# A change to a kernel

A Trainium2 kernel in raw Bass. Each change is traced through the code before it is run; then its result is given, and at the end why.

## The inputs

From the reference program:

~~~python
D_MODEL = 1024
BATCH = 1
SEQ = 512
DEPTH = 2
DEC_BATCH = 8
DEC_SEQ = 8
PAST_LEN = 4096
PAGE_SIZE = 128
D_MIX = D_MODEL
D_CONV = D_MIX // 4
CONV_WIDTH = 31
N_GDN_HEADS = 4
GDN_HEAD_DIM = D_MIX // (2 * N_GDN_HEADS)
D_GDN = N_GDN_HEADS * GDN_HEAD_DIM
GDN_CONV = 4
GDN_CHUNK = 64
D_LRU = D_MIX - D_CONV - D_GDN
N_LRU_BLOCKS = 4
LRU_BLOCK = D_LRU // N_LRU_BLOCKS
LRU_CONV = 4
LRU_C = 8.0
D_FF = 2816
N_EXPERTS = 8
TOP_K = 2
D_FF_EXPERT = 1408
MOE_BLOCK = 128
N_DENSE_LAYERS = (DEPTH + 1) // 2
N_MOE_LAYERS = DEPTH // 2
EPS = 1e-6
IN_SIZES = (D_CONV, D_CONV, 3 * D_GDN, D_GDN, N_GDN_HEADS, N_GDN_HEADS, D_LRU, D_LRU)
D_IN = sum(IN_SIZES)
kernel_name = 'hybrid_conv_gdn_rglru_adaln_step'
~~~

The reference program's inputs, by name, type and shape:

~~~text
x_prompt: float32 [1, 512, 1024]
x_sample: float32 [8, 8, 1024]
c_prompt: float32 [1, 1024]
c_sample: float32 [8, 1024]
state_conv_a: float32 [2, 8, 30, 256]
state_conv_qkv: float32 [2, 8, 3, 1536]
state_delta: float32 [2, 8, 4, 128, 128]
state_conv_lru: float32 [2, 8, 3, 256]
state_lru: float32 [2, 8, 256]
w_ada: float32 [2, 1024, 6144]
b_ada: float32 [2, 6144]
norm1: float32 [2, 1024]
norm2: float32 [2, 1024]
w_in: float32 [2, 1024, 3080]
w_out: float32 [2, 1024, 1024]
conv_a_w: float32 [2, 31, 256]
conv_a_b: float32 [2, 256]
ln_a_g: float32 [2, 256]
ln_a_b: float32 [2, 256]
conv_qkv_w: float32 [2, 4, 1536]
gdn_a_log: float32 [2, 4]
gdn_dt_bias: float32 [2, 4]
gdn_norm: float32 [2, 128]
conv_lru_w: float32 [2, 4, 256]
conv_lru_b: float32 [2, 256]
lru_w_a: float32 [2, 4, 64, 64]
lru_b_a: float32 [2, 256]
lru_w_i: float32 [2, 4, 64, 64]
lru_b_i: float32 [2, 256]
lru_lambda: float32 [2, 256]
lru_norm: float32 [2, 256]
ffn_wg: float32 [1, 1024, 2816]
ffn_wu: float32 [1, 1024, 2816]
ffn_wd: float32 [1, 2816, 1024]
router_w: float32 [1, 1024, 8]
router_b: float32 [1, 8]
moe_wg: float32 [1, 8, 1024, 1408]
moe_wu: float32 [1, 8, 1024, 1408]
moe_wd: float32 [1, 8, 1408, 1024]
final_norm: float32 [1024]
~~~

## The kernel

This version passes the check below. Parts that the changes do not touch are left out, as marked.

~~~python
from contextlib import ExitStack
import concourse.bass as bass
from concourse import mybir
F32 = mybir.dt.float32
U32 = mybir.dt.uint32
F32R = mybir.dt.float32r
ALU = mybir.AluOpType
ACT = mybir.ActivationFunctionType
AX_X = mybir.AxisListType.X
P = 128
L = 2
TP = 512
# ... lines 13 to 15 left out
T = TP + TS
HN = T // 2
# ... lines 18 to 22 left out
M_IN = 24
# ... lines 24 to 26 left out
H = 4
# ... lines 28 to 30 left out
RING = 4
SLOT = FE * P
WK = KD * P
# ... lines 34 to 42 left out
ROUNDS = max(-(-min(T, 2 * T // (r + 1)) // CAPS[r]) for r in range(NE))
# ... lines 44 to 50 left out
CW = WQ - 1 + TP + NB * (WQ - 1 + NS)
SO = WQ - 1 + TP
CA = WA - 1 + TP + NB * (WA - 1 + NS)
AO = WA - 1 + TP
A_VAL, A_GATE, LRU_X, LRU_G, QKV, ZT = 0, 2, 4, 6, 8, 20
# ... lines 56 to 61 stand in the diff
PC = {}
_n = 0
# ... lines 64 to 72 left out
AG = 4
ADA_WITH, ADA_MID = (2, 1), (5, 0)
IN_ROUNDS = M_CONV // 4
ADA_FIRST = L * M_ADA // AG - sum(ADA_WITH) * IN_ROUNDS - sum(ADA_MID)
ADA_BATCH = (0, ADA_FIRST, ADA_FIRST + ADA_WITH[0] * IN_ROUNDS, L * M_ADA // AG - ADA_WITH[1] * IN_ROUNDS, L * M_ADA // AG)
# ... lines 78 to 81 left out
FILL, TILE = {}, {}
# ... lines 83 to 87 left out
        FILL[_s, _l], TILE[_s, _l] = _f, _t
# ... lines 89 to 91 left out
def build(nc, io):
    ctx = ExitStack()
    with ctx:
        sb = lambda name, shape, dt=F32: ctx.enter_context(nc.sbuf_tensor(name, shape, dt))
        sem = lambda name: ctx.enter_context(nc.semaphore(name))
        xT = sb("xT", [P, KD, T])
        hT = sb("hT", [P, KD, T])
        ring_f = sb("ring", [P, RING3 * SLOT])
# ... lines 100 to 102 left out
        CO = sb("CO", [P, C_END])
# ... lines 104 to 137 left out
        with ExitStack() as mixers:
            mixer_sb = lambda name, shape: mixers.enter_context(nc.sbuf_tensor(name, shape, F32))
            PJ = mixer_sb("PJ", [P, M_IN * CW])
            UA = mixer_sb("UA", [P, 2, CA])
            QC = mixer_sb("QC", [P, 12, T])
            XA = mixer_sb("XA", [P, 2, T])
            XL = mixer_sb("XL", [P, 2, T])
# ... lines 145 to 167 left out
        PB = [ctx.enter_context(nc.psum_tensor(f"PB{i}", [P, 512], F32)) for i in range(8)]
        ROW = [PB[7 - b][:, 0:P] for b in range(2)]
        MID_ROW = [PB[2 - 2 * b][:, 0:P] for b in range(2)]
        PM, PS = [PB[0], PB[2]], [PB[1], PB[3]]
# ... lines 172 to 174 left out
        ring = ring_f[:, 0:RING * WK].rearrange("p (s c) -> p s c", s=RING)
# ... lines 176 to 182 left out
        work0 = QKV * CW
        def wk(i, n=1):
            return PJ[:, work0 + i * 512:work0 + (i + n) * 512]
        w4 = lambda i: wk(i).rearrange("p (h c) -> p h c", h=H)
        diag_g, diag_b = [PJ[:, i * 512:(i + 1) * 512].rearrange("p (h c) -> p h c", h=H) for i in range(2)]
        heads = lambda ap: ap.rearrange("p (h c) -> p h c", h=H)
        pjs = lambda i: PJ[:, i * 512:(i + 1) * 512]
        uaf, xaf, xlf = [t[:].rearrange("p c t -> p (c t)") for t in (UA, XA, XL)]
        OC, SQO, DDS = [heads(pjs(2)), heads(pjs(3)), heads(RS[:, 0:512])], heads(pjs(4)), heads(pjs(4))
# ... lines 192 to 195 left out
        KDEC = [heads(a) for a in (wk(0), xlf[:, 0:512], pjs(7))]
        VB = [heads(a) for a in (wk(1), xlf[:, 512:1024], pjs(8))]
# ... lines 198 to 208 stand in the diff
        SCAN = (4, 0, 1, 2, 3)
        WITH_STATE = (4, 1, 2, 3)
        SCALED_Q = (1, 4, 2, 3)
        NORMED = (0, 1, 4, 2, 3)
        GROUPS = ((0, 1, 4), (2, 3))
        buf = lambda n: 2 if n == 4 else n % 2
        prep = lambda l, n: NCH * l + PREP.index(n) + 1
        scan = lambda l, n: NCH * l + SCAN.index(n) + 1
        stated = lambda l, n: 4 * l + WITH_STATE.index(n) + 1
        qscaled = lambda l, n: 4 * l + SCALED_Q.index(n) + 1
        normed = lambda l, n: NCH * l + NORMED.index(n) + 1
        lw = lambda i: PJ[:, work0 + i * 2 * T:work0 + (i + 1) * 2 * T].rearrange("p (c t) -> p c t", c=2)
# ... lines 221 to 235 stand in the diff
            sm_mask sm_pe sm_upd small_exp small_exp2 small_ready sp_exp sq_ready sq_used
            st_done st_pe states_in t_done t_pe tr_evac um_ready vn_copied vn_pe vt_pe w3_used
            w_used wh_ready wl_ready x_ready xg_high xg_in xg_pe xg_ready xs_in xs_filled y_ready ya_ready yb_ready yc_pe yc_ready yc_sq yc_sqrt
            ye_ready ye_stored""".split()
        S = {n: sem(n) for n in names}
# ... lines 241 to 252 left out
        def slot_of(f0, s):
            return (f0 + s) % RING
        def wait_landed(eng, f0, s, j):
            eng.wait_ge(landed[(f0 + s) % RING], (j + ((f0 + s) // RING + 1)) * 16)
# ... lines 257 to 263 left out
        def _(sp):
# ... lines 265 to 280 left out
            for l in range(L):
                f0 = FILL["in", l]
# ... lines 283 to 294 left out
                last = 0 if ADA_MID[l] else 1
# ... lines 296 to 343 left out
            sp.wait_ge(S["y_ready"], KD)
            sp.dma_start(io["y"], hT[:]).then_inc(S["out_done"], 16)
# ... lines 346 to 360 stand in the diff
                for i in range(AG):
                    rows = slice(i * P // AG, (i + 1) * P // AG)
                    end = pe.matmul(row[rows, :], CQ[:, k, :], ada_buf[buf][:, i, k * P:(k + 1) * P], start=(k == 0), stop=(k == KD - 1),
                                    skip_group_check=True, tile_position=(0, i * P // AG))
            end.then_inc(S["ada_used"], 1)
# ... lines 366 to 372 stand in the diff
                    g = ADA_BATCH[2] + i
                    ada_turn(pe, g % 2, g + 1, slice(i * AG * G9, (i + 1) * AG * G9))
            def mid(i):
                mid_turn(i - 1)
                if i < ADA_MID[l]:
# ... lines 378 to 380 left out
                    pe.wait_ge(free_m[(i + 1) % 2], (TILE["z", l] + i + 1) // 2)
# ... lines 382 to 455 left out
            def kk_and_v(n):
# ... lines 457 to 464 left out
                if prep(l, n) > 1:
                    pe.wait_ge(S["tr_evac"], 2 * (prep(l, n) - 1))
# ... lines 467 to 469 left out
            def kq(n):
                tok, m, _ = chunk(n)
                for hh in range(H):
                    end = mm(bank4(2, m, m)[:, hh, :], QC[:, H + hh, tok], QC[:, hh, tok], start=True, stop=True)
                end.then_inc(S["kq_pe"], 1)
            def group_start(grp):
                pe.wait_ge(S["eg_ready"], qscaled(l, grp[-1]))
# ... lines 477 to 519 stand in the diff
                pe.wait_ge(S["st_done"], H * (4 * l + n))
                for hh in range(H):
# ... lines 522 to 530 stand in the diff
                if part == 0:
                    pe.wait_ge(S["qg_ready"], qscaled(l, n))
                    pe.wait_ge(S["o_copied"], scan(l, n) - 1)
# ... lines 534 to 553 left out
            def back_to_features(n):
                m = chunk(n)[1]
                pe.wait_ge(S["on_fin"], normed(l, n))
                for hh in range(H):
                    end = pe.transpose(bank4(5, P, m)[:, hh, :], OC[buf(n)][0:m, hh, :], ident[0:m, 0:m])
                end.then_inc(S["on_pe"], 1)
# ... lines 560 to 566 left out
            def fill_first(v):
# ... lines 568 to 575 left out
                if v == 5:
                    pe.wait_ge(S["vn_copied"], scan(l, 4))
                    pe.wait_ge(S["pad_ready"], 4 * (l + 1))
                    for hh in range(H):
                        mm(bank4(3, TS)[:, hh, :], QD[2][0:TS, hh, :], PCV[2][0:TS, hh, :], start=(hh == 0), stop=False, skip_group_check=True)
                    sample_product(bank4(3, TS), False).then_inc(S["o_pe"], 1)
            def fill_second(v):
                if v == 0:
                    pe.wait_ge(S["o_copied"], scan(l, 1))
# ... lines 585 to 587 left out
                elif v <= 5:
# ... lines 589 to 602 stand in the diff
                kq(n)
            for g, grp in enumerate(GROUPS):
                group_start(grp)
# ... lines 606 to 615 left out
                if g == 0:
# ... lines 617 to 629 left out
                    pe.wait_ge(S["dd_ready"], prep(l, 2))
# ... lines 631 to 640 left out
            outputs(2, 0)
# ... lines 642 to 647 stand in the diff
            new_v(3)
# ... lines 649 to 659 stand in the diff
            return pe.matmul(out, a[1], b[0], start=False, stop=last)
        def ffn_pe(pe, l):
            t0 = TILE["ffn", l]
            with pe.Fori(0, 2) as hv:
# ... lines 664 to 806 left out
        def _(pe):
            mm = pe.matmul
            def norm_sums(q):
                if q == 0:
                    pe.wait_ge(S["ones_ready"], 3)
                for k in range(KD):
                    pe.wait_ge(S["sq_ready"], KD * q + k + 1)
                    mm(PB[5][:, 0:HN], ONES[:], SQ[:, k % 2, 0:HN], start=(k == 0), stop=(k == KD - 1))
                    mm(PB[6][:, 0:HN], ONES[:], SQ[:, k % 2, HN:T], start=(k == 0), stop=(k == KD - 1)).then_inc(S["sq_used"], 1)
            def tile_mms(slot, b):
                for k in range(KD):
                    w = ring[:, slot, k * P:(k + 1) * P]
                    mm(PM[b][:, 0:HN], w, hT[:, k, 0:HN], start=(k == 0), stop=(k == KD - 1))
                    end = mm(PS[b][:, 0:HN], w, hT[:, k, HN:T], start=(k == 0), stop=(k == KD - 1))
                end.then_inc(S["w_used"], 1)
# ... lines 822 to 827 stand in the diff
                after = ADA_AFTER[l] if stage == "in" else ()
                def rnd(j, peeled):
                    for s in range(4):
                        wait_landed(pe, f0, s, j)
                        if not (peeled and t0 + s < 2):
                            wait_free(s % 2, j * 2 + (t0 + s) // 2)
# ... lines 834 to 838 left out
                        elif s - 1 in after:
                            i = after.index(s - 1)
# ... lines 841 to 847 stand in the diff
                if l == 0:
                    pe.wait_ge(S["c_act"], 1)
# ... lines 850 to 864 left out
                end.then_inc(S["ab_pe"], 1)
                def z_tile(i):
                    wait_landed(pe, FILL["z", l], i, 0)
                    wait_free(i % 2, (TILE["z", l] + i) // 2)
# ... lines 869 to 875 stand in the diff
                gemm(l, "out", KD)
# ... lines 877 to 883 left out
        def mixer_act(act, l, z_out, mid_row):
# ... lines 885 to 909 left out
            act.wait_ge(S["lru_tz"], 2 * (l + 1))
            fn(lw(4)[:], lw(2)[:], ACT.Sqrt).then_inc(S["lru_sqrt"], 1)
            z_out(1)
            act.wait_ge(S["ln_sum"], 2 * l + 2)
            fn(RS[:, 0:HN], PB[5][:, 0:HN], ACT.Sqrt, scale=1.0 / 256, bias=EPSC[:, 0:1]).then_inc(S["ln_mean"], 1)
            fn(RS[:, HN:T], PB[6][:, 0:HN], ACT.Sqrt, scale=1.0 / 256, bias=EPSC[:, 0:1]).then_inc(S["ln_mean"], 1)
# ... lines 916 to 919 left out
            for c in range(2):
# ... lines 921 to 927 stand in the diff
            for i in range(2 * H):
# ... lines 929 to 949 left out
            def exp_pairs(n):
                m = chunk(n)[1]
                act.wait_ge(S["dd_min"], prep(l, n))
                fn(DDS[0:m, :, 0:m], DDS[0:m, :, 0:m], ACT.Exp).then_inc(S["dd_exp"], 1)
            def exp_decay(n):
                m = chunk(n)[1]
                fn(QG[buf(n)][:, :, 0:m], bank4(6, P, m), ACT.Exp).then_inc(S["eg_ready"], 1)
            def scaled(n, bank, dst, i, ready):
                m = chunk(n)[1]
                act.wait_ge(ready, prep(l, n))
# ... lines 960 to 970 stand in the diff
                fn(PCV[buf(n)][0:m], bank4(2, m), ACT.Copy).then_inc(S["vn_copied"], 1)
            def copy_o(n):
                act.wait_ge(S["o_pe"], scan(l, n))
                m = chunk(n)[1]
                if n == 4:
                    act.wait_ge(S["yc_ready"], 2 * (l + 1))
                elif n >= 2:
                    act.wait_ge(S["on_pe"], normed(l, n - 2))
                fn(OC[buf(n)][0:m], bank4(3, m), ACT.Copy).then_inc(S["o_copied"], 1)
            def squares_of(n):
                m = chunk(n)[1]
                act.wait_ge(S["o_copied"], scan(l, n))
                if normed(l, n) > 1:
                    act.wait_ge(S["on_sq"], normed(l, n) - 1)
                for hh in range(H):
                    col = n * H + hh
                    e = fn(SQO[0:m, hh, :], OC[buf(n)][0:m, hh, :], ACT.Square, accum_out=OSUM[0:m, col:col + 1])
                e.then_inc(S["on_sq"], 1)
# ... lines 989 to 992 left out
            def normal(n):
                m = chunk(n)[1]
                act.wait_ge(S["on_scaled"], normed(l, n))
                for hh in range(H):
                    o = OC[buf(n)][0:m, hh, :]
                    e = fn(o, o, ACT.Copy, scale=OREC[0:m, n * H + hh:n * H + hh + 1])
                e.then_inc(S["on_fin"], 1)
            act.wait_ge(S["rk_ready"], l + 1)
            for n in GROUPS[0]:
                scaled(n, 0, KDEC[buf(n)], 8, S["kt_pe"])
                exp_pairs(n)
# ... lines 1004 to 1028 stand in the diff
                        exp_pairs(n + 2)
                        copy_o(n)
                        act.wait_ge(S["st_pe"], 4 * l + n + 1)
# ... lines 1032 to 1037 stand in the diff
            copy_v(3)
            root_of(2)
            normal(2)
# ... lines 1041 to 1049 left out
        def ffn_act(act, l):
            fn, t0, q = act.activation, TILE["ffn", l], 2 * l + 1
# ... lines 1052 to 1054 left out
            def high(hv, i, first=False):
# ... lines 1056 to 1081 left out
        def moe_act(act, l):
# ... lines 1083 to 1103 left out
            def pass_rows(dram, rd, p):
                o, c = OFFS[RANKS[p]], CAPS[RANKS[p]]
                rows = dram.rearrange("(r t) d -> r t d", r=ROUNDS)[bass.ds(rd, 1)]
# ... lines 1107 to 1110 left out
            def high(rd, q):
# ... lines 1112 to 1184 left out
        def _(act):
# ... lines 1186 to 1220 left out
            for l in range(L):
# ... lines 1222 to 1227 left out
                f0 = FILL["in", l]
# ... lines 1229 to 1263 left out
        def mixer_dve(dve, l, then, log1p_steps, modulation):
            t0 = TILE["in", l]
# ... lines 1266 to 1313 left out
            dve.scalar_tensor_tensor(sm(0), sm(10), -1.0, sm(10), ALU.mult, ALU.min).then_inc(S["ab_gates"], 1)
# ... lines 1315 to 1325 left out
                dve.scalar_tensor_tensor(XA[:, c, HN:T], PB[6][:, 0:HN], -1.0 / 256, XA[:, c, HN:T], ALU.mult, ALU.add).then_inc(S["ln_sub"], 1)
# ... lines 1327 to 1346 left out
            dve.tensor_copy(sn[:, :, 1:G9], hs[:, :, TP:T].rearrange("p c (b s) -> p c b s", s=NS)[:, :, :, NS - 1]).then_inc(S["lru_new"], 1)
            dve.wait_ge(S["lru_new"], l + 1)
            dve.wait_ge(S["gelu_ready"], 2 * (l + 1))
            for c in range(2):
                then(dve.tensor_tensor(hs[:, c, 0:TP], hs[:, c, 0:TP], pj[:, LRU_G + c, SO - TP:SO], ALU.mult))
                gs = pj[:, LRU_G + c, SO:CW].rearrange("p (b c) -> p b c", c=WQ - 1 + NS)[:, :, WQ - 1:]
                dve.tensor_tensor(pv_s(hs[:, c, TP:T]), pv_s(hs[:, c, TP:T]), gs, ALU.mult).then_inc(S["lru_scan"], 1)
            dve.wait_ge(S["ln_mean"], 2 * (l + 1))
            then(dve.reciprocal(RS[:], RS[:]))
# ... lines 1356 to 1363 stand in the diff
            then(dve.tensor_copy(SM[:, 5, 0:16], PB[7][:, 84:100]))
            then(dve.tensor_copy(SM[0:TS, 5, 16:20], PB[7][0:TS, 100:104]))
            then(dve.tensor_copy(ELS[:].rearrange("p b h -> p (b h)"), PB[7][:, 104:136]))
            dve.tensor_tensor(sm(7), sm(5), sm(4), ALU.subtract).then_inc(S["small_ready"], 1)
            dve.wait_ge(S["lru_scan"], 2 * (l + 1))
            dve.wait_ge(S["yc_sqrt"], 2 * (l + 1))
            then(dve.reciprocal(RS[:], RS[:]))
            for c in range(2):
                dve.scalar_tensor_tensor(hT[:, 6 + c, :], hs[:, c, :], par("lru_norm", l, c), RS[:], ALU.mult, ALU.mult).then_inc(S["yc_ready"], 1)
            dve.wait_ge(S["yc_ready"], 2 * (l + 1))
# ... lines 1374 to 1391 left out
            def weights(n):
                m = chunk(n)[1]
                mask = tri if n < 4 else btri
                dd, uu, qd = DDS[0:m, :, 0:m], UU[buf(n)][0:m, :, 0:m], QD[buf(n)][0:m, :, 0:m]
                dve.wait_ge(S["dd_exp"], prep(l, n))
                for hh in range(H):
                    ins = dve.scalar_tensor_tensor(dd[:, hh], dd[:, hh], SM[0:m, 13, n * H + hh:n * H + hh + 1], mask[0:m, :], ALU.mult, ALU.mult)
                then(ins)
                dve.wait_ge(S["mat_pe"], prep(l, n))
# ... lines 1401 to 1429 stand in the diff
                for hh in range(H):
                    v = VB[buf(n)][0:m, hh, :]
                    ins = dve.scalar_tensor_tensor(v, bank4(1, m)[:, hh, :], SM[0:m, 15, n * H + hh:n * H + hh + 1], v, ALU.mult, ALU.add)
# ... lines 1433 to 1450 left out
                dve.scalar_tensor_tensor(OVAR[0:m, c], OSUM[0:m, c], 1.0 / P, QE[0:m, c], ALU.mult, ALU.add).then_inc(S["on_var"], 1)
# ... lines 1452 to 1456 left out
            def gated(n):
                tok, m, _ = chunk(n)
                dve.wait_ge(S["on_pe"], normed(l, n))
                dve.wait_ge(S["silu_z"], l + 1)
                o, src = hT[:, 2:2 + H, tok], bank4(5, P, m)
                if n < 4:
                    z = pj[:, ZT:ZT + H, SO - TP + n * P:SO - TP + (n + 1) * P]
                    dve.scalar_tensor_tensor(o, src, par("gdn_norm", l), z, ALU.mult, ALU.mult).then_inc(S["yb_ready"], 1)
                    return
                for hh in range(H):
                    z = pj[:, ZT + hh, SO:CW].rearrange("p (b c) -> p b c", c=WQ - 1 + NS)[:, :, WQ - 1:]
                    ins = dve.scalar_tensor_tensor(pv_s(o[:, hh, :]), pv_s(src[:, hh, :]), par("gdn_norm", l), z, ALU.mult, ALU.mult)
                ins.then_inc(S["yb_ready"], 1)
# ... lines 1470 to 1475 stand in the diff
                        if v == 0:
                            first_level(n)
                        elif v < chunk(n)[2]:
# ... lines 1479 to 1481 left out
                    if g == 1 and v == 0:
# ... lines 1483 to 1509 stand in the diff
            gated(2)
            variance(3)
            inverse_root(3)
            gated(3)
        def ffn_dve(dve, l, residual_at):
            t0, q = TILE["ffn", l], 2 * l + 1
            def low(hv, i):
                s, w = i % RING3, WK if i % G3 < 2 * FE else SLOT
                dve.wait_ge(S["wh_ready"], hv * G3 + (i + 1))
                dve.tensor_tensor(VL[:, s, 0:w], raw3(s, w), f32(VH[:, s, 0:w]), ALU.subtract).then_inc(S["wl_ready"], 1)
            def act_low(hv, pair):
                dve.wait_ge(S["ah_ready"], hv * FE + (pair + 1))
                dve.tensor_tensor(AL[:, pair, :], AF[:, pair % 2, :], f32(AH[:, pair, :]), ALU.subtract).then_inc(S["al_ready"], 1)
# ... lines 1523 to 1539 left out
                        dve.sem_inc(S["af_ready"], 1)
# ... lines 1541 to 1550 left out
        def moe_dve(dve, l, then):
# ... lines 1552 to 1592 left out
            def low(rd, i):
# ... lines 1594 to 1619 left out
                        dve.tensor_tensor(BL[:, pair, 0:c], AF[:, pair % 2, 0:c], f32(BH[:, pair, 0:c]), ALU.subtract).then_inc(S["ma_low"], 1)
# ... lines 1621 to 1633 left out
                            dve.tensor_tensor(total[:, pair % 2, 0:c], second[:, pair % 2, 0:c], PB[b][:, 0:c], ALU.add).then_inc(S["me_sum"], 1)
# ... lines 1635 to 1638 left out
                                dve.tensor_tensor(a, SQ[:, pair % 2, 0:c], UP2[:, pair % 2, 0:c], ALU.mult).then_inc(S["ma_ready"], 1)
# ... lines 1640 to 1643 left out
                            dve.tensor_tensor(a, SQ[:, pair % 2, 0:c], PB[b][:, 0:c], ALU.mult).then_inc(S["ma_ready"], 1)
# ... lines 1645 to 1659 left out
            dve.sem_inc(S["cmb_ready"], 1)
# ... lines 1661 to 1688 left out
            dve.tensor_tensor(G12[:, 0, :], MX[:, :, 1], MX[:, :, 0], ALU.subtract).then_inc(S["lam_abs"], 1)
# ... lines 1690 to 1701 left out
        def _(dve):
            own = [0]
            def then(ins):
                own[0] += 1
                ins.then_inc(S["dve_own"], 1)
                dve.wait_ge(S["dve_own"], own[0])
# ... lines 1708 to 1717 left out
            def modulation(b):
                dve.wait_ge(S["mod_pe"], ADA_BATCH[b + 1])
                for l in range(L):
                    first, last = AG * ADA_BATCH[b], AG * ADA_BATCH[b + 1]
# ... lines 1722 to 1749 left out
            def residual_at(l, b, m, g0):
# ... lines 1751 to 1755 left out
                dve.tensor_tensor(pv_s(tmp), pv_s(PS[b][:, HP:HN]), gm[:, 1:G9].unsqueeze(2).broadcast_to([P, NB, NS]), ALU.mult).then_inc(free_s[b], 1)
# ... lines 1757 to 1764 left out
            for r in range(NE):
# ... lines 1766 to 1771 stand in the diff
            then(dve.tensor_scalar(LM[:, :, 2, :], lam, -1.0, 0.0, ALU.mult, ALU.max))
# ... lines 1773 to 1778 left out
            for l in range(L):
                norm_apply(2 * l)
                mixer_dve(dve, l, then, log1p_steps, modulation)
                f0 = FILL["out", l]
# ... lines 1783 to 1798 left out
        def _(pool):
            own = [0]
            def then(ins):
                own[0] += 1
                ins.then_inc(S["pool_own"], 1)
                pool.wait_ge(S["pool_own"], own[0])
            for l in range(L):
# ... lines 1806 to 1843 left out
                def diagonals(n):
                    m = chunk(n)[1]
                    col = lambda i: SM[0:m, i, n * H:(n + 1) * H].unsqueeze(2).broadcast_to([m, H, m])
                    rows = lambda ap: ap[0:m, :].unsqueeze(1).broadcast_to([m, H, m])
# ... lines 1848 to 1852 left out
                    pool.tensor_tensor(diag_b[0:m, :, 0:m], rows(ident[:, 0:m]), col(14), ALU.mult).then_inc(S["diag_ready"], 1)
                def scaled_q(n):
                    tok, m, _ = chunk(n)
                    pool.wait_ge(S["eg_ready"], qscaled(l, n))
                    if n == 4:
                        pool.wait_ge(S["ks_pe"], stated(l, 4))
                        for q in range(2):
                            pool.tensor_tensor(pad_in(q), quarter(QC[:, 0:H, TP:T], q), quarter(QG[2], q), ALU.mult).then_inc(S["pad_ready"], 1)
                        pool.sem_inc(S["qg_ready"], 1)
# ... lines 1862 to 1873 stand in the diff
                    pool.tensor_scalar(MB[b % 2][0:TS], KDEC[2][0:TS], bm[:, b:b + 1], None, ALU.mult).then_inc(S["sm_mask"], 1)
# ... lines 1875 to 1877 left out
                pool.wait_ge(S["l2_pe"], 2 * H * (l + 1))
# ... lines 1879 to 1891 stand in the diff
                            scaled_q(4)
# ... lines 1893 to 1933 left out
    same = (t[:, None] // NS) == (t[None, :] // NS)
# ... lines 1935 to 2009 left out
~~~

## The check

Each version is built for the chip and then run in the instruction-level simulator with its race detector on. The run must end, and the outputs must be finite and agree with the reference within bounds. A version can fail by a data race, a semaphore race, a deadlock, NaN or inf, wrong values, a read of memory that it has not written, or a refusal by the build. The simulator fills memory that was never written with NaN and refuses most reads of bytes that still belong to an earlier tile.

## Change 1, to the kernel above

~~~diff
--- before.py
+++ after.py
@@ -56,6 +56,8 @@
 LEVELS = 7
 SLEVELS = 3
 NCH = 5
+Q = 32
+QLEVELS = 5
 C_ID, C_TRI, C_BTRI, C_BONE, C_BM, C_IOTA, C_LVL = 0, 128, 256, 320, 384, 392, 400
 C_SLOT = C_LVL + LEVELS * P
 C_END = C_SLOT + CAP + 2
@@ -198,11 +200,16 @@
         QG = [heads(a) for a in (wk(2), pjs(5), uaf[:, 1054:1310])]
         QD = [heads(a) for a in (wk(3), pjs(6), uaf[:, 1388:1644])]
         UU = [heads(a) for a in (wk(4), wk(11), xaf[:, 0:256])]
-        UM = [heads(a) for a in (wk(5), wk(12), xaf[:, 256:512])]
         PCV = [heads(a) for a in (wk(6), wk(13), uaf[:, 0:512])]
         halves = lambda ap: ap.rearrange("p (a h c) -> p a h c", a=2, h=2)
-        TT = [[halves(wk(7 + g)) for g in range(2)], [halves(wk(9 + g)) for g in range(2)],
-              [halves(xaf[:, 512 + 256 * g:768 + 256 * g]) for g in range(2)]]
+        um_flat = [PJ[:, work0 + 5 * 512:work0 + 5 * 512 + 5 * P], PJ[:, work0 + 12 * 512:work0 + 12 * 512 + 5 * P], xaf[:, 256:256 + 3 * P]]
+        UM = [a.rearrange("p (v h c) -> p v h c", h=H, c=Q) for a in um_flat]
+        pc_flat = [wk(6), wk(13), uaf[:, 0:512]]
+        PD = [a[:, P:2 * P].rearrange("p (h c) -> p h c", h=H) for a in pc_flat]
+        PC64 = [a[:, 2 * P:4 * P].rearrange("p (h c) -> p h c", h=H) for a in pc_flat]
+        TC = [a.rearrange("p (a h c) -> p a h c", a=2, h=H) for a in (wk(7)[:, 0:256], wk(9)[:, 0:256], xaf[:, 640:896])]
+        T64, TT64, TTX = [[heads(wk(i)[:, o:o + 256]) for i in (7 + d, 9 + d)] for d, o in ((0, 256), (1, 0), (1, 256))]
+        UC = [heads(a) for a in (wk(8)[:, 256:384], wk(10)[:, 256:384], xaf[:, 896:1024])]
         MB = [VB[2], heads(xaf[:, 512:1024])]
         QE, OSUM, OVAR, OREC = [SM[:, i, :] for i in (10, 11, 0, 1)]
         PREP = (0, 1, 4, 2, 3)
@@ -221,15 +228,17 @@
         ident, tri = CO[:, C_ID:C_ID + P], CO[:, C_TRI:C_TRI + P]
         btri, bone = CO[0:TS, C_BTRI:C_BTRI + TS], CO[0:TS, C_BONE:C_BONE + TS]
         bm, iota = CO[0:TS, C_BM:C_BM + NB], CO[:, C_IOTA:C_IOTA + NE]
-        lvl = lambda v, n: CO[0:n, C_LVL + v * P:C_LVL + v * P + n]
+        LVQ = CO[:, C_LVL + QLEVELS * P:C_LVL + QLEVELS * P + QLEVELS * Q].rearrange("p (v c) -> p v c", c=Q)
+        IDQ = CO[:, C_LVL + QLEVELS * P + QLEVELS * Q:C_LVL + QLEVELS * P + (QLEVELS + 1) * Q]
+        quad = lambda j: slice(j * Q, (j + 1) * Q)
         par = lambda name, l, i=0, w=1: PA[:, l, PC[name][0] + i:PC[name][0] + i + w]
         pv_s = lambda ap: ap.rearrange("p (b s) -> p b s", s=NS)
-        names = """pad_ready on_fin on_var um_first ada_used ada_in0 ada_in1 ss_in ab_gates ab_pe af_ready ah_ready al_ready bc_pe c_act cmb_pe cmb_ready
+        names = """t64_ready uuc_ready uu_ready pad_ready on_fin on_var ada_used ada_in0 ada_in1 ss_in ab_gates ab_pe af_ready ah_ready al_ready bc_pe c_act cmb_pe cmb_ready
             consts conv_a conv_l conv_q dd_exp dd_min dd_ready diag_ready dve_own eg_ready f_ready fg_ready free_m0 free_m1
             free_s0 free_s1 gc_pe gelu_ready glu_ready h_main h_mul h_small
             hh_ready hl_ready ht_pe htk_ready in_small kq_pe ks_pe kt_pe l2_pe l2_sq
-            lam_abs lg_copied lg_rows ln_done ln_mean ln_sq ln_sub ln_sum ln_used lru_g_pe
-            lru_new lru_scan lru_sqrt lru_t lru_tz mat_pe ma_high ma_low ma_ready me_second me_silu me_sum me_up
+            lam_abs lg_copied lg_rows ln_done ln_mean ln_sq ln_sub ln_sum lru_g_pe
+            lru_new lru_scan lru_sqrt lru_t lru_tz mat_pe ma_high ma_low ma_ready me_second me_silu me_sum
             mk_ready mod_done mod_pe mw_high mw_low mw_used nr_ready
             o_copied o_pe on_pe on_scaled on_sq on_sqrt ones_ready out_done out_states p_copied p_pe pads_ready
             pool_own q_silu qg_ready r_ready rk_ready row_out rs_sqrt silu_z
@@ -346,15 +355,17 @@
             sp.wait_ge(S["out_done"], 16)
         def chunk(n):
             return (slice(n * P, n * P + P), P, LEVELS) if n < 4 else (slice(TP, T), TS, SLEVELS)
-        BANK_P, BANK_T, BANK_SM = (6, 4), (7, 0), (3, 2)
-        inv_t = lambda n, hh: TT[buf(n)][hh // 2][:, 0, hh % 2, :]
-        inv_tt = lambda n, hh: TT[buf(n)][hh // 2][:, 1, hh % 2, :]
+        BANK_INV, BANK_SM = (6, 7, 5), (3, 2)
         INV = [(n, v) for grp in GROUPS for v in range(LEVELS) for n in grp if v < chunk(n)[2]]
         MERGES = [x for x in INV if x[1] > 0]
         inv = lambda l, n, v: len(INV) * l + INV.index((n, v))
+        full = lambda l, n: 4 * l + (0, 1, 2, 3).index(n)
         merge = lambda l, n, v: len(MERGES) * l + MERGES.index((n, v))
         bank4 = lambda i, rows=P, w=P: PB[i][0:rows, 0:H * w].rearrange("p (h c) -> p h c", h=H)
-        p_out = lambda g, m: PB[BANK_P[g]][0:m, 0:2 * P].rearrange("p (h c) -> p h c", h=2)[:, :, 0:m]
+        p_out = lambda n: PB[BANK_INV[buf(n)]][:, 0:P].rearrange("p (h c) -> p h c", h=H)
+        t_out = lambda n: PB[BANK_INV[buf(n)]][:, P:3 * P].rearrange("p (a h c) -> p a h c", a=2, h=H)
+        p64_out = lambda n: PB[BANK_INV[buf(n)]][P // 2:P, 0:2 * P].rearrange("p (h c) -> p h c", h=H)
+        t64_out = lambda n: PB[BANK_INV[buf(n)]][0:P // 2, 0:2 * P].rearrange("p (h c) -> p h c", h=H)
         quads = ident.rearrange("p (q c) -> p q c", q=AG)[:, :, 0:G9]
         def ada_mms(pe, buf, row):
             for k in range(KD):
@@ -366,7 +377,7 @@
         def ada_turn(pe, b, done, col):
             pe.wait_ge(S["row_out"], done)
             pe.matmul(PB[4][:, col].rearrange("p (q c) -> p q c", q=AG), MROW[:, b, :], quads, start=True, stop=True).then_inc(S["mod_pe"], 1)
-        def mixer_pe(pe, l, z_tile):
+        def mixer_pe(pe, l, z_tile, out_begun):
             mm = pe.matmul
             def mid_turn(i):
                 if 0 <= i < ADA_MID[l]:
@@ -477,43 +488,46 @@
                 pe.wait_ge(S["tr_evac"], 2 * prep(l, grp[-1]))
                 pe.wait_ge(S["dd_ready"], prep(l, grp[-1]))
             def power(n, v):
-                m = chunk(n)[1]
-                i = INV.index((n, v))
+                m, b = chunk(n)[1], buf(n)
                 if v == 0:
-                    pe.wait_ge(S["um_first"], prep(l, n))
+                    pe.wait_ge(S["um_ready"], prep(l, n))
                 else:
-                    pe.wait_ge(S["um_ready"], merge(l, n, v) + 1)
-                um = UM[buf(n)]
-                for g in range(2):
-                    if i > 0 and INV[i - 1][1] > 0:
-                        pe.wait_ge(S["p_copied"], 2 * merge(l, *INV[i - 1]) + g + 1)
-                    elif i > 0:
-                        pe.wait_ge(S["t_done"], 2 * inv(l, *INV[i - 1]) + g + 1)
-                    if v > 0:
-                        pe.wait_ge(S["t_done"], 2 * inv(l, n, v - 1) + g + 1)
-                    for hh in (2 * g, 2 * g + 1):
-                        out = PB[BANK_P[g]][0:m, hh % 2 * P:hh % 2 * P + m]
-                        if v == 0:
-                            end = pe.transpose(out, um[0:m, hh, 0:m], ident[0:m, 0:m])
-                        else:
-                            end = mm(out, um[0:m, hh, 0:m], inv_t(n, hh)[0:m, 0:m], start=True, stop=True)
-                    end.then_inc(S["p_pe"], 1)
+                    pe.wait_ge(S["t_done"], inv(l, n, v - 1) + 1)
+                if v < QLEVELS:
+                    for hh in range(H):
+                        for j in range(m // Q):
+                            end = mm(p_out(n)[quad(j), hh, :], UM[b][quad(j), v, hh, :], IDQ[quad(j), :] if v == 0 else TC[b][quad(j), 0, hh, :],
+                                     start=True, stop=True, tile_position=(j * Q, j * Q))
+                elif v == QLEVELS:
+                    for hh in range(H):
+                        for j in (0, 2):
+                            end = mm(p_out(n)[quad(j + 1), hh, :], UU[b][quad(j), hh, (j + 1) * Q:(j + 2) * Q], TC[b][quad(j), 0, hh, :],
+                                     start=True, stop=True, tile_position=(j * Q, (j + 1) * Q))
+                else:
+                    pe.wait_ge(S["t64_ready"], full(l, n) + 1)
+                    for hh in range(H):
+                        end = mm(p64_out(n)[:, hh, :], UU[b][0:P // 2, hh, P // 2:P], T64[b][0:P // 2, hh, :],
+                                 start=True, stop=True, tile_position=(0, P // 2))
+                end.then_inc(S["p_pe"], 1)
             def merged(n, v):
-                m, levels = chunk(n)[1:]
-                i = MERGES.index((n, v))
-                pc = PCV[buf(n)]
-                for g in range(2):
-                    pe.wait_ge(S["p_copied"], 2 * merge(l, n, v) + g + 1)
-                    if i > 0:
-                        pe.wait_ge(S["t_done"], 2 * inv(l, *MERGES[i - 1]) + g + 1)
-                    out = halves(PB[BANK_T[g]])
-                    for hh in (2 * g, 2 * g + 1):
-                        if v < levels - 1:
-                            mm(out[0:m, 0, hh % 2, 0:m], inv_tt(n, hh)[0:m, 0:m], pc[0:m, hh, 0:m], start=True, stop=True)
-                        end = mm(out[0:m, 1, hh % 2, 0:m], pc[0:m, hh, 0:m], inv_tt(n, hh)[0:m, 0:m], start=True, stop=True)
-                    end.then_inc(S["t_pe"], 1)
+                m, b = chunk(n)[1], buf(n)
+                pe.wait_ge(S["p_copied"], merge(l, n, v) + 1)
+                t, pc = TC[b], PD[b]
+                for hh in range(H):
+                    if v < QLEVELS:
+                        for j in range(m // Q):
+                            mm(t_out(n)[quad(j), 0, hh, :], t[quad(j), 1, hh, :], pc[quad(j), hh, :], start=True, stop=True, tile_position=(j * Q, j * Q))
+                            end = mm(t_out(n)[quad(j), 1, hh, :], pc[quad(j), hh, :], t[quad(j), 1, hh, :], start=True, stop=True, tile_position=(j * Q, j * Q))
+                    elif v == QLEVELS:
+                        mm(t_out(n)[quad(1), 0, hh, :], t[quad(1), 1, hh, :], pc[quad(1), hh, :], start=True, stop=True, tile_position=(Q, Q))
+                        for j in (0, 2):
+                            end = mm(t_out(n)[quad(j), 1, hh, :], pc[quad(j + 1), hh, :], t[quad(j + 1), 1, hh, :],
+                                     start=True, stop=True, tile_position=((j + 1) * Q, j * Q))
+                    else:
+                        end = mm(t64_out(n)[:, hh, :], PC64[b][P // 2:P, hh, :], TT64[b][P // 2:P, hh, :], start=True, stop=True, tile_position=(P // 2, 0))
+                end.then_inc(S["t_pe"], 1)
             def t_final(n, last):
-                pe.wait_ge(S["t_done"], 2 * inv(l, n, last) + 2)
+                pe.wait_ge(S["t_done"], inv(l, n, last) + 1)
             def k_state(n):
                 tok = chunk(n)[0]
                 pe.wait_ge(S["tr_evac"], 2 * prep(l, n + 1 if n == 1 else 3))
@@ -522,9 +536,17 @@
                     end = mm(bank4(1)[:, hh, :], QC[:, H + hh, tok], SPR[:, hh, :], start=True, stop=True)
                 end.then_inc(S["ks_pe"], 1)
             def new_v(n):
-                m = chunk(n)[1]
+                m, b = chunk(n)[1], buf(n)
+                out, v = bank4(2, m), VB[b]
+                low, high = slice(0, P // 2), slice(P // 2, P)
                 for hh in range(H):
-                    end = mm(bank4(2, m)[:, hh, :], inv_tt(n, hh)[0:m, 0:m], VB[buf(n)][0:m, hh, :], start=True, stop=True)
+                    if n == 4:
+                        for j in range(m // Q):
+                            end = mm(out[quad(j), hh, :], TC[b][quad(j), 1, hh, :], v[quad(j), hh, :], start=True, stop=True, tile_position=(j * Q, j * Q))
+                    else:
+                        mm(out[low, hh, :], TT64[b][low, hh, :], v[low, hh, :], start=True, stop=True, tile_position=(0, 0))
+                        mm(out[high, hh, :], TT64[b][high, hh, :], v[high, hh, :], start=True, stop=False, tile_position=(P // 2, P // 2))
+                        end = mm(out[high, hh, :], TTX[b][low, hh, :], v[low, hh, :], start=False, stop=True, tile_position=(0, P // 2))
                 end.then_inc(S["vn_pe"], 1)
             def outputs(n, part):
                 o, b = bank4(3), buf(n)
@@ -589,14 +611,11 @@
                     sample_update(v + 1)
                 if v == 5:
                     sample_update(7)
-                if v == 2:
+                if v == 5:
                     back_to_features(0)
-                if v == 3:
+                if v == 6:
                     pe.wait_ge(S["yb_ready"], normed(l, 0))
                     back_to_features(1)
-                if v == 4:
-                    pe.wait_ge(S["yb_ready"], normed(l, 1))
-                    back_to_features(4)
             for n in GROUPS[0]:
                 decays_and_k(n)
                 kk_and_v(n)
@@ -642,6 +661,8 @@
             new_state(2)
             outputs(2, 1)
             k_state(3)
+            pe.wait_ge(S["yb_ready"], normed(l, 1))
+            back_to_features(4)
             pe.wait_ge(S["r_ready"], stated(l, 3))
             t_final(3, LEVELS - 1)
             pe.wait_ge(S["vn_copied"], scan(l, 2))
@@ -649,11 +670,16 @@
             outputs(3, 0)
             new_state(3)
             outputs(3, 1)
+            pe.wait_ge(S["ya_ready"], 2 * (l + 1))
+            pe.wait_ge(S["yc_ready"], 2 * (l + 1))
+            pe.wait_ge(S["t_done"], len(INV) * (l + 1))
+            out_begun(0)
             pe.wait_ge(S["yb_ready"], normed(l, 4))
             back_to_features(2)
+            pe.wait_ge(S["o_copied"], NCH * (l + 1))
+            out_begun(1)
             pe.wait_ge(S["yb_ready"], normed(l, 2))
             back_to_features(3)
-            pe.wait_ge(S["o_copied"], NCH * (l + 1))
         def three(pe, out, a, b, first, last):
             pe.matmul(out, a[0], b[0], start=first, stop=False)
             pe.matmul(out, a[0], b[1], start=False, stop=False)
@@ -822,6 +848,13 @@
             def wait_free(b, count):
                 pe.wait_ge(free_m[b], count)
                 pe.wait_ge(free_s[b], count)
+            OTHER, DELTA = (0, 1, 6, 7), (2, 3, 4, 5)
+            def out_part(l, s, rows):
+                for k in rows:
+                    w = ring[:, slot_of(FILL["out", l], s), k * P:(k + 1) * P]
+                    mm(PM[s][:, 0:HN], w, hT[:, k, 0:HN], start=(k == OTHER[0]), stop=(k == DELTA[-1]))
+                    end = mm(PS[s][:, 0:HN], w, hT[:, k, HN:T], start=(k == OTHER[0]), stop=(k == DELTA[-1]))
+                return end
             def gemm(l, stage, nt):
                 f0, t0 = FILL[stage, l], TILE[stage, l]
                 na = ADA_WITH[l] if stage == "in" else 0
@@ -841,7 +874,14 @@
                             ada_turn(pe, ((s - 1) // 2) % 2, j * na + (ADA0[l] + i + 1), bass.ds(j * (na * AG * G9) + i * AG * G9, AG * G9))
                 if t0 == 0:
                     rnd(0, True)
-                with pe.Fori(1 if t0 == 0 else 0, nt // 4) as j:
+                if stage == "out":
+                    for s in range(2):
+                        out_part(l, s, DELTA).then_inc(S["w_used"], 1)
+                    for s in range(2, 4):
+                        wait_landed(pe, f0, s, 0)
+                        wait_free(s % 2, (t0 + s) // 2)
+                        tile_mms(slot_of(f0, s), s % 2)
+                with pe.Fori(1 if t0 == 0 or stage == "out" else 0, nt // 4) as j:
                     rnd(j, False)
             for l in range(L):
                 norm_sums(2 * l)
@@ -869,7 +909,11 @@
                     if 0 < i <= ADA_MID[l]:
                         pe.wait_ge(S["row_out"], ADA_BATCH[2] + i)
                     tile_mms(slot_of(FILL["z", l], i), i % 2)
-                mixer_pe(pe, l, z_tile)
+                def out_begun(s):
+                    wait_landed(pe, FILL["out", l], s, 0)
+                    wait_free(s, (TILE["out", l] + s) // 2)
+                    out_part(l, s, OTHER)
+                mixer_pe(pe, l, z_tile, out_begun)
                 pe.wait_ge(S["ya_ready"], 2 * (l + 1))
                 pe.wait_ge(S["yb_ready"], NCH * (l + 1))
                 pe.wait_ge(S["yc_ready"], 2 * (l + 1))
@@ -921,7 +965,7 @@
                 act.wait_ge(S["lru_scan"], 2 * l + c + 1)
                 fn(SQ[:, c, :], lw(3)[:, c, :], ACT.Square).then_inc(S["yc_sq"], 1)
             act.wait_ge(S["yc_pe"], l + 1)
-            act.wait_ge(S["ln_used"], l + 1)
+            act.wait_ge(S["ln_done"], 2 * (l + 1))
             fn(RS[:, 0:HN], PB[5][:, 0:HN], ACT.Sqrt, scale=1.0 / 256, bias=EPSC[:, 0:1]).then_inc(S["yc_sqrt"], 1)
             fn(RS[:, HN:T], PB[6][:, 0:HN], ACT.Sqrt, scale=1.0 / 256, bias=EPSC[:, 0:1]).then_inc(S["yc_sqrt"], 1)
             mid_row(4)
@@ -960,11 +1004,28 @@
                 for hh in range(H):
                     e = fn(dst[0:m, hh, :], bank4(bank, m)[:, hh, :], ACT.Copy, scale=SM[0:m, i, n * H + hh:n * H + hh + 1])
                 e.then_inc(S["tr_evac"], 1)
+            def diagonal_blocks(n):
+                act.wait_ge(S["uu_ready"], prep(l, n))
+                for j in range(chunk(n)[1] // Q):
+                    e = fn(UC[buf(n)][quad(j)], UU[buf(n)][quad(j), :, j * Q:(j + 1) * Q], ACT.Copy)
+                e.then_inc(S["uuc_ready"], 1)
+            def level_blocks(n):
+                b = buf(n)
+                act.wait_ge(S["pad_ready"], 4 * l + 1)
+                act.wait_ge(S["t_done"], inv(l, n, QLEVELS - 1) + 1)
+                for j in range(P // Q):
+                    c = slice(j % 2 * Q, (j % 2 + 1) * Q)
+                    if j < 2:
+                        fn(T64[b][quad(j), :, c], TC[b][quad(j), 0], ACT.Copy)
+                    e = fn(TT64[b][quad(j), :, c], TC[b][quad(j), 1], ACT.Copy)
+                e.then_inc(S["t64_ready"], 1)
             def copy_powers(n, v):
                 m = chunk(n)[1]
-                for g in range(2):
-                    act.wait_ge(S["p_pe"], 2 * inv(l, n, v) + g + 1)
-                    fn(PCV[buf(n)][0:m, 2 * g:2 * g + 2, 0:m], p_out(g, m), ACT.Copy).then_inc(S["p_copied"], 1)
+                act.wait_ge(S["p_pe"], inv(l, n, v) + 1)
+                if v <= QLEVELS:
+                    fn(PD[buf(n)][0:m], p_out(n)[0:m], ACT.Copy).then_inc(S["p_copied"], 1)
+                else:
+                    fn(PC64[buf(n)][P // 2:P], p64_out(n), ACT.Copy).then_inc(S["p_copied"], 1)
             def copy_v(n):
                 m = chunk(n)[1]
                 act.wait_ge(S["vn_pe"], scan(l, n))
@@ -1004,25 +1065,28 @@
                 if n in SCALED_Q:
                     exp_decay(n)
                 scaled(n, 1, VB[buf(n)], 2, S["vt_pe"])
+                diagonal_blocks(n)
             for g, grp in enumerate(GROUPS):
                 for v in range(LEVELS):
                     for n in grp:
                         if 0 < v < chunk(n)[2]:
                             copy_powers(n, v)
+                    if v == QLEVELS:
+                        for n in grp[0:2]:
+                            level_blocks(n)
                     if g == 0 and v == 5:
                         copy_v(4)
                     if g == 0 and v == 6:
                         copy_o(4)
-                    if g == 1 and v == 0:
-                        act.wait_ge(S["dd_ready"], prep(l, 3))
-                        squares_of(0)
-                        squares_of(1)
-                        squares_of(4)
-                    if g == 1 and v == 1:
+                    if g == 1 and v < 3:
+                        if v == 0:
+                            act.wait_ge(S["dd_ready"], prep(l, 3))
+                        squares_of(NORMED[v])
+                    if g == 1 and v == 3:
                         for n in (0, 1, 4):
                             root_of(n)
-                    if g == 1 and v in (2, 3, 4):
-                        normal(NORMED[v - 2])
+                    if g == 1 and v >= 4:
+                        normal(NORMED[v - 4])
                 if g == 0:
                     for n in (0, 1):
                         copy_v(n)
@@ -1032,6 +1096,7 @@
                         scaled(n + 2, 0, KDEC[n], 8, S["kt_pe"])
                         exp_decay(n + 2)
                         scaled(n + 2, 1, VB[n], 2, S["vt_pe"])
+                        diagonal_blocks(n + 2)
             copy_v(2)
             copy_o(2)
             squares_of(2)
@@ -1356,8 +1421,6 @@
             for c in range(2):
                 ins = dve.tensor_tensor(XA[:, c, :], XA[:, c, :], RS[:], ALU.mult)
                 ins.then_inc(S["ln_done"], 1)
-            dve.wait_ge(S["ln_done"], 2 * (l + 1))
-            dve.sem_inc(S["ln_used"], 1)
             dve.wait_ge(S["gc_pe"], l + 1)
             then(dve.tensor_copy(SM[:, 4, 0:16], PB[7][:, 64:80]))
             then(dve.tensor_copy(SM[0:TS, 4, 16:20], PB[7][0:TS, 80:84]))
@@ -1401,29 +1464,39 @@
                 if n == 4:
                     dve.wait_ge(S["ya_ready"], 2 * (l + 1))
                 then(dve.tensor_tensor(uu, bank4(7, m, m), dd, ALU.mult))
-                then(dve.tensor_tensor(uu, uu, bank4(5, m, m), ALU.mult))
-                dve.tensor_tensor(UM[buf(n)][0:m, :, 0:m], uu, lvl(0, m).unsqueeze(1).broadcast_to([m, H, m]), ALU.mult).then_inc(S["um_first"], 1)
+                dve.tensor_tensor(uu, uu, bank4(5, m, m), ALU.mult).then_inc(S["uu_ready"], 1)
                 dve.wait_ge(S["kq_pe"], prep(l, n))
                 if n in (2, 3):
                     dve.wait_ge(S["o_pe"], scan(l, n - 2))
                 dve.tensor_tensor(qd, bank4(2, m, m), dd, ALU.mult).then_inc(S["dd_ready"], 1)
+            def all_masks(n):
+                m = chunk(n)[1]
+                levels = min(chunk(n)[2], QLEVELS)
+                dve.wait_ge(S["uuc_ready"], prep(l, n))
+                dve.tensor_tensor(UM[buf(n)][0:m], UC[buf(n)][0:m].unsqueeze(1).broadcast_to([m, levels, H, Q]),
+                                  LVQ[0:m, 0:levels].unsqueeze(2).broadcast_to([m, levels, H, Q]), ALU.mult).then_inc(S["um_ready"], 1)
             def first_level(n):
                 m = chunk(n)[1]
-                dve.wait_ge(S["um_first"], prep(l, n))
-                for g in range(2):
-                    t = TT[buf(n)][g]
-                    mb2 = ident[0:m, 0:m].unsqueeze(1).broadcast_to([m, 2, m])
-                    then(dve.tensor_tensor(t[0:m, 1, :, 0:m], mb2, UM[buf(n)][0:m, 2 * g:2 * g + 2, 0:m], ALU.subtract))
-                    dve.wait_ge(S["p_pe"], 2 * inv(l, n, 0) + g + 1)
-                    dve.tensor_tensor(t[0:m, 0, :, 0:m], mb2, p_out(g, m), ALU.subtract).then_inc(S["t_done"], 1)
+                dve.wait_ge(S["um_ready"], prep(l, n))
+                t, eye = TC[buf(n)], IDQ[0:m].unsqueeze(1).broadcast_to([m, H, Q])
+                dve.tensor_tensor(t[0:m, 1], eye, UM[buf(n)][0:m, 0], ALU.subtract)
+                dve.wait_ge(S["p_pe"], inv(l, n, 0) + 1)
+                dve.tensor_tensor(t[0:m, 0], eye, p_out(n)[0:m], ALU.subtract).then_inc(S["t_done"], 1)
             def next_level(n, v):
-                m, levels = chunk(n)[1:]
-                a = slice(0, 2) if v < levels - 1 else slice(1, 2)
-                for g in range(2):
-                    dve.wait_ge(S["t_pe"], 2 * merge(l, n, v) + g + 1)
-                    dve.wait_ge(S["t_done"], 2 * inv(l, n, v - 1) + g + 1)
-                    t = TT[buf(n)][g][0:m, a, :, 0:m]
-                    dve.tensor_tensor(t, t, halves(PB[BANK_T[g]])[0:m, a, :, 0:m], ALU.subtract).then_inc(S["t_done"], 1)
+                m, b = chunk(n)[1], buf(n)
+                dve.wait_ge(S["t_pe"], merge(l, n, v) + 1)
+                dve.wait_ge(S["t_done"], inv(l, n, v - 1) + 1)
+                if v < QLEVELS:
+                    t = TC[b][0:m]
+                    dve.tensor_tensor(t, t, t_out(n)[0:m], ALU.subtract).then_inc(S["t_done"], 1)
+                elif v == QLEVELS:
+                    dve.wait_ge(S["pad_ready"], 4 * l + 1)
+                    dve.tensor_scalar(T64[b][quad(1), :, 0:Q], t_out(n)[quad(1), 0], -1.0, None, ALU.mult)
+                    for j in (0, 2):
+                        e = dve.tensor_scalar(TT64[b][quad(j), :, Q:2 * Q], t_out(n)[quad(j), 1], -1.0, None, ALU.mult)
+                    e.then_inc(S["t_done"], 1)
+                else:
+                    dve.tensor_scalar(TTX[b][0:P // 2], t64_out(n), -1.0, None, ALU.mult).then_inc(S["t_done"], 1)
             def residual_v(n):
                 m = chunk(n)[1]
                 dve.wait_ge(S["ks_pe"], stated(l, n))
@@ -1470,6 +1543,7 @@
             for n in GROUPS[0]:
                 decay_pairs(n)
                 weights(n)
+                all_masks(n)
             for g, grp in enumerate(GROUPS):
                 for v in range(LEVELS):
                     for n in grp:
@@ -1483,27 +1557,31 @@
                         sample_state(0)
                         sample_state(1)
                         residual_v(2)
+                    if g == 1 and v == 3:
                         for n in (0, 1, 4):
                             variance(n)
-                    if g == 1 and v == 1:
+                    if g == 1 and v == 4:
                         for n in (0, 1, 4):
                             inverse_root(n)
                     if g == 1 and 0 < v <= 5:
                         sample_state(v + 1)
                     if g == 1 and v == 5:
                         sample_state(7)
-                    if g == 1 and v in (2, 3, 4):
-                        gated(NORMED[v - 2])
+                    if g == 1 and v in (5, 6):
+                        gated(NORMED[v - 5])
                 if g == 0:
                     decay_pairs(2)
                     state(0)
                     weights(2)
                     residual_v(1)
+                    all_masks(2)
                     decay_pairs(3)
                     state(1)
                     weights(3)
+                    all_masks(3)
             state(2)
             residual_v(3)
+            gated(4)
             variance(2)
             inverse_root(2)
             state(3)
@@ -1766,6 +1844,10 @@
                 then(dve.memset(RANKED[:, 0, r:r + 1], float(CAPS[r])))
                 then(dve.memset(RANKED[:, 1, r:r + 1], float(OFFS[r])))
             dve.wait_ge(S["consts"], 8 * 16)
+            full_masks = CO[:, C_LVL:C_LVL + QLEVELS * P].rearrange("p (v c) -> p v c", c=P)
+            for j in range(P // Q):
+                then(dve.tensor_copy(LVQ[quad(j)], full_masks[quad(j), :, j * Q:(j + 1) * Q]))
+                then(dve.tensor_copy(IDQ[quad(j)], ident[quad(j), j * Q:(j + 1) * Q]))
             o = PC["lru_lambda"][0]
             lam = PA[:, :, o:o + 2]
             dve.scalar_tensor_tensor(LM[:, :, 0, :], lam, -1.0, lam, ALU.mult, ALU.min).then_inc(S["lam_abs"], 1)
@@ -1862,12 +1944,6 @@
                         return
                     qg = QG[buf(n)][:, :, 0:m]
                     pool.tensor_tensor(qg, QC[:, 0:H, tok], qg, ALU.mult).then_inc(S["qg_ready"], 1)
-                def level_mask(n, v):
-                    m = chunk(n)[1]
-                    pool.wait_ge(S["p_pe"], 2 * inv(l, n, v - 1) + 2)
-                    if v == 1:
-                        pool.wait_ge(S["t_done"], 2 * inv(l, n, 0) + 2)
-                    pool.tensor_tensor(UM[buf(n)][0:m, :, 0:m], UU[buf(n)][0:m, :, 0:m], lvl(v, m).unsqueeze(1).broadcast_to([m, H, m]), ALU.mult).then_inc(S["um_ready"], 1)
                 def sample_mask(b):
                     if b >= 2:
                         pool.wait_ge(S["sm_pe"], NB * l + b - 1)
@@ -1879,13 +1955,13 @@
                 pool.memset(pad[:, 0:H * 256], 0.0).then_inc(S["pool_own"], 1)
                 own[0] += 1
                 pool.wait_ge(S["pool_own"], own[0])
+                for b in range(2):
+                    then(pool.memset(T64[b], 0.0))
+                    then(pool.memset(TT64[b], 0.0))
                 for q in range(2):
                     pool.tensor_copy(pad_in(q), quarter(QC[:, H:2 * H, TP:T], q)).then_inc(S["pad_ready"], 1)
                 for g, grp in enumerate(GROUPS):
                     for v in range(1, LEVELS):
-                        for n in grp:
-                            if v < chunk(n)[2]:
-                                level_mask(n, v)
                         if g == 0 and v == 2:
                             diagonals(2)
                         if g == 0 and v == 4:
~~~

### Trace

1. The hunks, in order.
- Constants `Q = 32` and `QLEVELS = 5`.
- Buffers: `UM` becomes `[P, levels, H, 32]`; `TT` is replaced by `PD`, `PC64`, `TC`, `T64`, `TT64`, `TTX` and `UC`.
- `lvl` is replaced by `LVQ` and `IDQ` inside `CO`. Semaphores `t64_ready`, `uuc_ready` and `uu_ready` are added; `um_first`, `ln_used` and `me_up` go.
- Inverse banks become 6, 7, 5, one per chunk buffer.
- `mixer_pe` gains `out_begun`; `power`, `merged` and `new_v` use row and column tiles.
- `back_to_features` calls move; the out GEMM's first two tiles are split over rows `OTHER` and `DELTA`.
- ACT waits `ln_done`; it gains `diagonal_blocks` and `level_blocks`, and the norm work moves by levels.
- DVE gains `all_masks` and new level functions, and builds `LVQ`/`IDQ` at the start.
- Pool loses `level_mask` and gains four memsets.

2. Layout. T is 576 and CW is 603, so the work area has 12*603 = 7236 columns; `wk(13)` ends at 7168. `UM[0]` takes 640 columns: `wk(5)` and `wk(6)[0:128]`. `PD[0]` is `wk(6)[128:256]`, `PC64[0]` is `wk(6)[256:512]`. `TC[0]` and `T64[0]` share `wk(7)`; `TT64[0]` and `TTX[0]` share `wk(8)`; `UC[0]` lies inside `TTX[0]`. For the sample chunk, `UM`, `TC` and `UC` are xaf 256:640, 640:896 and 896:1024.

3. Does `all_masks(2)` destroy `PCV[0]` through the tail in `wk(6)`? It waits `uuc_ready`, given by ACT's `diagonal_blocks(2)`. That stands after `copy_o(0)`, which waits `o_pe`, and after `act.wait_ge(S["st_pe"], 4 * l + n + 1)`. Both readers of chunk 0's new V have finished. In the same way `UC[0]` over `TTX[0]` is safe, since `copy_v(0)` waited `vn_pe`. Within one chunk, `all_masks` reads `UC` long before level 6 writes `TTX`.

4. Constants. `LVQ` and `IDQ` take 192 of the 256 columns of mask levels 5 and 6, which nothing printed reads any more. They are written after `consts` reaches 128, each copy under `then`. PE reads `IDQ` only after `um_ready`, a later DVE increment. Each copy keeps its partitions, with starts at 0, 32, 64 and 96.

5. First levels. For n=0, ACT copies diagonal blocks after `uu_ready`, DVE multiplies after `uuc_ready`, and PE's `power(0,0)` waits `um_ready`. `first_level` waits its own `um_ready`, then `p_pe`, which becomes 1 in layer 0. Tiles (0,0), (32,32), (64,64), (96,96) write their own quadrants of bank 6. Could a wait cycle arise? ACT `diagonal_blocks(4)` now waits on `weights(4)` and so on `ya_ready`; earlier, ACT's first `copy_powers` already depended on `dd_ready` of chunk 4 through `group_start`, so the edge is not new.

6. Middle trip, (0,3). PE waits `t_done`, writes p columns 0:128; ACT copies to `PD`; PE waits `p_copied`, writes t columns 128:384; DVE waits `t_pe`. PE's next write waits that `t_done`. ACT and DVE never touch one bank together here. Every start clears bits only of already completed results.

7. Level 5. `power` gives L·T0 in quadrants 1 and 3. Quadrants 0 and 2 of `p_out` hold older finite values, copied but unused. `merged` gives T1·P in quadrant 1 and its transposes in quadrants 0 and 2, and DVE negates them into `T64` and `TT64`. ACT fills the diagonal blocks. The remaining zero blocks come from Pool; both writers wait `pad_ready` at 4l+1. That count has four increments per layer, and the memsets precede the first under `then`. Level 6 waits `t64_ready`, indices 1 to 4 per layer for chunks 0, 1, 2, 3, and ACT issues them in that order. Its result −(T·P)ᵀ becomes `TTX`. The algebra closes, and the 64-row tiles match their partitions.

8. Do Pool's memsets meet older data? `T64[0]` is work columns 3840:4096 and `TT64[0]` 4096:4352, both inside `lw(3)`, columns 3456:4608. `lw(3)` is the recurrence result that ACT squares, and DVE reads `hs` again for `yc_ready`. The printed wait before the memset is `l2_pe`. ACT's own square read precedes the `l2` squares, if these are in the left-out loop, so that side is ordered. The DVE read is not ordered by `l2_pe` on printed lines. The calls of `diagonals` for chunks 0, 1, 4 are not printed; the loop shown starts with `diagonals(2)`. The single `diag_b` buffer suggests that they run earlier and follow PE and DVE progress, which would supply the order. The deciding lines are left out, so this stays a risk.

9. `new_v` for a full chunk: tile (64,64) starts the high half, then tile (0,64) accumulates into it. The bits of that head's columns are set by the first, and each later head's start clears only finished heads. Values are right. The Trainium skill's PSUM page warns that writes from different row tiles into one bank and quadrant can collide when they run together. No wait stands between these two. On the chip that is a hazard; whether the simulator's detector treats two same-queue matmuls so is not shown. This is the second risk.

10. Early out tiles. `out_begun(0)` writes PB0 and PB1: `tr_evac` was waited, and `r_ready` for chunk 3 means bank 1 was read. Rows 0, 1, 6, 7 of `hT` are covered by `ya_ready` and `yc_ready`. `out_begun(1)` writes PB2 and PB3 after `o_copied` reaches 5(l+1), and ACT's `copy_v(3)` precedes `copy_o(3)`. start is at k=0, stop at k=5 in `DELTA`, after all `yb_ready`. Each tile gives one `w_used`. Tiles 2 and 3 wait for evacuation of tiles 0 and 1, whose increments were already issued; the Fori then starts at 1. `new_state`'s bank is left out, so bank 0 against it cannot be tested.

11. Norm schedule in group 1. Squares run at v 0 to 2, DVE variance and ACT roots at 3, inverse root at 4, `normal(0)` at 4, PE `back_to_features(0)` and `gated(0)` at 5. At 6, PE waits `yb_ready` for chunk 0, already issued by DVE at 5. `back_to_features(4)` waits chunk 1's `gated` at 6. DVE runs `residual_v(3)` before `gated(4)`, and PE issued `k_state(3)` before its wait. No cycle. Bank 5 is free of inverses in group 1, since chunks 2 and 3 use 6 and 7.

12. `ln_used` removed: ACT now waits both `ln_done` increments before overwriting `RS`. DVE's next use of `RS` follows `yc_sqrt`. That closes.

13. Weighing. No certain fault stands on the printed lines. The riskiest new access is the Pool memset over `lw(3)`, which no printed line closes; next come the row tiles of `new_v`. The most intricate reuse, `UM` over `PCV`, closes at ACT's `o_pe` and `st_pe` waits. The forecast is a pass, with a data race the main alternative.

Verdict before the run: it passes the check (chance of passing: 62 in 100).

### Result

The version failed with a data race.

~~~text
PsumBankConflict: PSUM bank conflict (core 0): PE WRITE(PB2) and the earlier PE WRITE(PB2) both use PSUM bank 2, partitions 64-95, and nothing orders them: the earlier instruction is PE instruction #1792 and engine PE is only synchronized with PE instructions through #1786. PSUM collision: two Tensor Engine matmuls from different row tiles (stationary operands at SBUF partitions 64 and 0, tiling mode 64x64) write the same PSUM bank quadrant (partitions 64-127 and 64-127) without ordering. The PE array runs different row tiles of one tiling mode concurrently; on trn2 this is NRT error 1004 (PSUM_COLLISION) at 4 or more fp32 columns per matmul and silently wrong sums at 1-2 columns.
Prior Instruction I-4361 :  PE Matmult out=[dt.float32@PB2_set+32768:[[512, 64], [1, 128]]] in=[dt.float32@PJ_set+931544:[[14472, 64], [1, 128]], dt.float32@PJ_set+935128:[[14472, 64], [1, 64]]] start_tensor_calc=True stop_tensor_calc=False tile_size=(64, 64) tile_position=(64, 64) 
Current Instruction I-4362 :  PE Matmult out=[dt.float32@PB2_set+32768:[[512, 64], [1, 128]]] in=[dt.float32@PJ_set+5336:[[14472, 64], [1, 128]], dt.float32@PJ_set+9176:[[14472, 64], [1, 64]]] start_tensor_calc=False stop_tensor_calc=True tile_size=(64, 64) tile_position=(0, 64) 
~~~

## Trying a fix

Step 9 found this fault. In `new_v(0)`, I-4361 at tile (64, 64) and I-4362 at tile (0, 64) write PB2, partitions 64-127, without a wait. Storing both stationary halves at TTX's columns makes the sum one 128-row matmul, with no second write and no new semaphore.

~~~diff
--- before.py
+++ after.py
@@ -525,5 +525,5 @@
                                      start=True, stop=True, tile_position=((j + 1) * Q, j * Q))
                     else:
-                        end = mm(t64_out(n)[:, hh, :], PC64[b][P // 2:P, hh, :], TT64[b][P // 2:P, hh, :], start=True, stop=True, tile_position=(P // 2, 0))
+                        end = mm(t64_out(n)[:, hh, :], PC64[b][P // 2:P, hh, :], TTX[b][P // 2:P, hh, :], start=True, stop=True, tile_position=(P // 2, 0))
                 end.then_inc(S["t_pe"], 1)
             def t_final(n, last):
@@ -546,6 +546,5 @@
                     else:
                         mm(out[low, hh, :], TT64[b][low, hh, :], v[low, hh, :], start=True, stop=True, tile_position=(0, 0))
-                        mm(out[high, hh, :], TT64[b][high, hh, :], v[high, hh, :], start=True, stop=False, tile_position=(P // 2, P // 2))
-                        end = mm(out[high, hh, :], TTX[b][low, hh, :], v[low, hh, :], start=False, stop=True, tile_position=(0, P // 2))
+                        end = mm(out[high, hh, :], TTX[b][:, hh, :], v[:, hh, :], start=True, stop=True, tile_position=(0, P // 2))
                 end.then_inc(S["vn_pe"], 1)
             def outputs(n, part):
@@ -1018,5 +1017,7 @@
                     if j < 2:
                         fn(T64[b][quad(j), :, c], TC[b][quad(j), 0], ACT.Copy)
-                    e = fn(TT64[b][quad(j), :, c], TC[b][quad(j), 1], ACT.Copy)
+                    if j == 3:
+                        fn(TTX[b][quad(j), :, 0:Q], TC[b][quad(j), 1], ACT.Copy, scale=0.0)
+                    e = fn((TT64 if j < 2 else TTX)[b][quad(j), :, c], TC[b][quad(j), 1], ACT.Copy)
                 e.then_inc(S["t64_ready"], 1)
             def copy_powers(n, v):
@@ -1494,5 +1495,5 @@
                     dve.tensor_scalar(T64[b][quad(1), :, 0:Q], t_out(n)[quad(1), 0], -1.0, None, ALU.mult)
                     for j in (0, 2):
-                        e = dve.tensor_scalar(TT64[b][quad(j), :, Q:2 * Q], t_out(n)[quad(j), 1], -1.0, None, ALU.mult)
+                        e = dve.tensor_scalar((TT64 if j < 2 else TTX)[b][quad(j), :, Q:2 * Q], t_out(n)[quad(j), 1], -1.0, None, ALU.mult)
                     e.then_inc(S["t_done"], 1)
                 else:
~~~

The upper output half now has one writer per head, and the lower half lies in other quadrants, so the collision is gone. `UC` shares TTX's columns, but `all_masks` has read it before `t_done` of level 4, and ACT zeroes the missing block anew per chunk. Risks are the 128-by-64 tile, which the printed code does not use, and later faults in the early out tiles that the first stop hid. A pass is more likely than not. Chance of passing: 70 in 100.

The patched version passed the check.

The pass confirms that one writer per head removes the row-tile collision; the patched version was not run on a chip. The patch cures the fault and gives up the separate row tiles of the upper half. The forecast's 128-by-64 tile "which the printed code does not use" is false in shape: `kq(4)` has a 128-row, 64-column stationary operand; column start 64 already stands in `power` at level 6, and only the two together are new among the printed lines. Pool still zeroes rows 64-127 of `TT64`, now needlessly.

## Why change 1 failed

The deciding rule is on the Trainium skill's PSUM page: different row tiles may not access one bank × quadrant together, and software must order them. Before the change, `new_v` issued one untiled matmul per head with `inv_tt(n, hh)`, so no output had two row tiles as writers. A chip would be harmed: these outputs are 128 columns wide, and the page measured error 1004 at 4 or more.

The trace in hindsight. Step 9 found the exact pair and then let it go. It wrote "Values are right" and "whether the simulator's detector treats two same-queue matmuls so is not shown", although the page that it cited puts synchronization between row tiles on software. The printed `tile_position=(P // 2, P // 2)` and `(0, P // 2)`, the shared `out[high, hh, :]` and the missing wait already showed that nothing orders the pair. Nor is "Values are right" safe when the two writes can collide.

Step 13 is therefore false in saying "No certain fault": no wait orders the pair in any run, and it should have ranked above the memset.

Step 8's open risk, the Pool memset over `lw(3)`, did not come true: the patched version still clears `T64` and `TT64`, and it passed with the race detector on. The lines that would show the order are left out.

To carry over. When a matmul is split into PE tiles, compare the row tile and the output bank × quadrant of each pair of matmuls that no wait orders, those that accumulate and those of the next head included. Different row tiles of one tiling mode into one bank quadrant need explicit ordering, because sharing the PE queue does not order them for PSUM.
